# A change to a kernel

A Trainium2 kernel in Tile. Each change is traced through the code before it is run; then its result is given, and at the end why.

## The inputs

From the reference program:

~~~python
D_MODEL = 2048
BATCH = 1
SEQ = 256
DEPTH = 1
NSA_HEADS = 8
NSA_KV_HEADS = 2
NSA_GROUP = NSA_HEADS // NSA_KV_HEADS
HEAD_DIM = 128
NSA_DIM = NSA_HEADS * HEAD_DIM
NSA_KV_DIM = NSA_KV_HEADS * HEAD_DIM
CMP_BLOCK = 32
CMP_STRIDE = 16
SEL_BLOCK = 64
SEL_TOPK = 16
WINDOW = 512
WIN_Q_BLOCK = 128
SEL_Q_BLOCK = 64
ROPE_THETA = 10000.0
FORCE_SCORE = 1e9
DN_HEADS = 8
DN_HEAD_DIM = 128
DN_DIM = DN_HEADS * DN_HEAD_DIM
DN_CHUNK = 64
CONV_K = 4
D_FF = -(-(8 * D_MODEL) // (3 * 256)) * 256
NORM_EPS = 1e-6
NEG_INF = -1e30
IN_SPLITS = (NSA_DIM, 6 * NSA_KV_DIM, 3 * NSA_HEADS, 3 * DN_DIM, DN_DIM, DN_HEADS, DN_HEADS, 2 * D_MODEL)
N_IN = sum(IN_SPLITS)
kernel_name = 'hybrid_nsa_gdn_block'
_drawn_inputs = setup_inputs
def setup_inputs(seed: int = 0) -> dict:
    key = jax.random.key(seed)
    ks = jax.random.split(key, 24)
    def nrm(k, shape, fan_in):
        return jax.random.normal(k, shape, jnp.float32) * fan_in ** -0.5
    def gain(k, shape):
        return 1.0 + 0.02 * jax.random.normal(k, shape, jnp.float32)
    dt = jnp.exp(jax.random.uniform(ks[5], (DEPTH, DN_HEADS), jnp.float32, math.log(1e-3), math.log(1e-1)))
    return {
        'x': jax.random.normal(ks[0], (BATCH, SEQ, D_MODEL), jnp.float32),
        'norm1_w': gain(ks[1], (DEPTH, D_MODEL)),
        'w_in': nrm(ks[2], (DEPTH, D_MODEL, N_IN), D_MODEL),
        'conv_w': nrm(ks[3], (DEPTH, CONV_K, 1, 3 * DN_DIM), CONV_K),
        'a_log': jnp.log(jax.random.uniform(ks[4], (DEPTH, DN_HEADS), jnp.float32, 1.0, 16.0)),
        'dt_bias': dt + jnp.log(-jnp.expm1(-dt)),
        'dn_norm_w': gain(ks[6], (DEPTH, DN_HEAD_DIM)),
        'cmp_pe_k': 0.02 * jax.random.normal(ks[7], (DEPTH, CMP_BLOCK, HEAD_DIM), jnp.float32),
        'cmp_w1_k': nrm(ks[8], (DEPTH, CMP_BLOCK * HEAD_DIM, HEAD_DIM), CMP_BLOCK * HEAD_DIM),
        'cmp_w2_k': nrm(ks[9], (DEPTH, HEAD_DIM, HEAD_DIM), HEAD_DIM),
        'cmp_pe_v': 0.02 * jax.random.normal(ks[10], (DEPTH, CMP_BLOCK, HEAD_DIM), jnp.float32),
        'cmp_w1_v': nrm(ks[11], (DEPTH, CMP_BLOCK * HEAD_DIM, HEAD_DIM), CMP_BLOCK * HEAD_DIM),
        'cmp_w2_v': nrm(ks[12], (DEPTH, HEAD_DIM, HEAD_DIM), HEAD_DIM),
        'w_up_nsa': nrm(ks[13], (DEPTH, NSA_DIM, D_MODEL), NSA_DIM),
        'w_up_dn': nrm(ks[14], (DEPTH, DN_DIM, D_MODEL), DN_DIM),
        'w_o': nrm(ks[15], (DEPTH, D_MODEL, D_MODEL), D_MODEL),
        'norm2_w': gain(ks[16], (DEPTH, D_MODEL)),
        'w_ffn_gate': nrm(ks[17], (DEPTH, D_MODEL, D_FF), D_MODEL),
        'w_ffn_up': nrm(ks[18], (DEPTH, D_MODEL, D_FF), D_MODEL),
        'w_ffn_down': nrm(ks[19], (DEPTH, D_FF, D_MODEL), D_FF),
        'norm_f_w': gain(ks[20], (D_MODEL,)),
    }
def setup_inputs(seed=0):
    import zlib
    import numpy as np
    out = dict(_drawn_inputs(seed))
    spreads = {}
    factors = {'norm1_w': 4.38,
     'dn_norm_w': 8.0,
     'cmp_pe_k': 64.0,
     'cmp_pe_v': 64.0,
     'norm2_w': 13.811,
     'norm_f_w': 8.253}
    for name, (base, spread) in spreads.items():
        noise = np.random.default_rng([zlib.crc32(name.encode()), seed]).standard_normal(out[name].shape)
        drawn = base * np.exp(spread * noise) if base else spread * noise
        out[name] = __import__('jax').numpy.asarray(drawn.astype(out[name].dtype))
    for name, factor in factors.items():
        out[name] = (out[name] * factor).astype(out[name].dtype)
    return out
~~~

## The kernel

This version passes the check below. Parts that the changes do not touch are left out, as marked.

~~~python
import math
from contextlib import ExitStack
import concourse.bass as bass
import concourse.tile as tile
from concourse import mybir
F32 = mybir.dt.float32
F32R = mybir.dt.float32r
I32 = mybir.dt.int32
AF = mybir.ActivationFunctionType
OP = mybir.AluOpType
AX = mybir.AxisListType
P = 128
# ... lines 13 to 15 left out
DFF = 5632
NFG = DFF // 512
SEVEN = (18, 19, 20, 21, 10, 11, 12, 13, 14, 15, 16, 17)
LONE = (2, 4, 6, 8, 10)
WO7 = (0, 2, 4, 6)
EPS = 1e-6
ZW = 4288
XW = (4144, 4112, ZW)
# ... lines 24 to 29 stand in the diff
          ("dnw", 128), ("alog", 8), ("dtb", 8)]
def offsets(table):
    o, d = 0, {}
    for n, w in table:
        d[n] = (o, w)
        o += w
    return d, o
class Arena:
# ... lines 38 to 46 left out
    def alloc(self, shape, segs="m", p=P):
        n = math.prod(shape)
        n = (n + 7) // 8 * 8
        for s in segs:
# ... lines 51 to 53 left out
            for i, (o, m) in enumerate(free):
# ... lines 55 to 58 left out
class Buf:
# ... lines 60 to 68 left out
    def free(self):
        f = self.arena.segs[self.seg][1]
        f.append((self.o, self.n))
# ... lines 72 to 78 left out
class Kern:
# ... lines 80 to 84 left out
    def nm(self, s):
        self.uid += 1
        return f"{s}{self.uid}"
    def add(self, gen, lane=0):
        self.lanes[lane].append(gen)
    def pump(self):
        self.pumps += 1
        for q in self.lanes:
            while q:
                try:
                    next(q[0])
                    break
                except StopIteration:
                    q.pop(0)
    def drain(self):
        while any(self.lanes):
# ... lines 101 to 131 stand in the diff
        hi = self.wp.tile([P, 1024], F32R, tag="hi", bufs=self.NH, name=self.nm("hi"))
        lo = self.wp.tile([P, 1088], F32R, tag="lo", bufs=self.NH, name=self.nm("lo"))
        hv = hi[:, :m * w].rearrange("p (k n) -> p k n", n=w)
        lv = lo[:, o:o + m * w].rearrange("p (k n) -> p k n", n=w)
        with self.tc.high_priority(offset=self.HP):
            nc.scalar.activation(hv, v, AF.Copy)
            nc.vector.tensor_tensor(lv, v, hv.bitcast(F32), op=OP.subtract)
        return hv, lv
    def group(self, srcs, acts, w=512, t_outer=False):
        if t_outer:
            ps = [self.aux("mm")[:], self.aux("mm")[:]]
        else:
            bank = self.pmain.tile([P, 2, 512], F32, tag="mm", name=self.nm("mm"))
            ps = [bank[:, t, :] for t in range(2)]
        n = len(srcs)
        tail = []
        for c, src in enumerate(srcs):
            rv = self.load(src, w)
            for h in range(2):
                hv, lv = self.split(rv[h], w)
                parts = []
                for k in range(2):
                    i = c * 4 + h * 2 + k
                    parts.append((w, acts(i), hv, lv, k, i == 0, i == 4 * n - 1))
                if t_outer and 2 * c + h >= 2 * n - 3:
                    tail += parts
                else:
                    for part in parts:
                        for t in range(2):
                            self.nat_mm(ps[t], t, *part)
                self.pump()
        for t in range(2):
            for part in tail:
                self.nat_mm(ps[t], t, *part)
        return ps
# ... lines 167 to 190 stand in the diff
        for ps in self.chunks_t(srcs, acts):
            pass
        if out is None:
            return ps
        self.nc.scalar.activation(out, ps, AF.Copy)
        return out
    def chunks_t(self, srcs, acts):
        nc = self.nc
        ps = self.pmain.tile([P, 2, 512], F32, tag="mm", name=self.nm("mm"))[:, :, 0:256]
        n = len(srcs)
        for c, src in enumerate(srcs):
            rv = self.load(src, 256, nk=8)
            for h in range(2):
                hv, lv = self.split(rv[h], 256, 16 * self.nudge)
                self.nudge = False
                for p in range(3):
                    for k in range(4):
                        a = acts(c * 8 + h * 4 + k)
                        for f in range(2):
                            nc.tensor.matmul(ps[:, f], (hv, hv, lv)[p][:, k, f * P:f * P + P], a[:, p % 2, :],
                                             start=c + h + p + k == 0, stop=c == n - 1 and h + p + k == 6,
                                             skip_group_check=True)
                self.pump()
            yield ps
# ... lines 215 to 220 left out
    def hilo2(self, hi, lo, v):
        self.pin(self.nc.scalar.activation(hi, v, AF.Copy))
        self.nc.vector.tensor_tensor(lo, v, hi.bitcast(F32), op=OP.subtract)
    def nat_mm(self, ps, t, w, a, hv, lv, k, begin, last):
        nc = self.nc
        o = ps[:, :w]
        sl = slice(t * P, (t + 1) * P)
        nc.tensor.matmul(o, a[:, 0, sl], hv[:, k, :], start=begin, stop=False)
        nc.tensor.matmul(o, a[:, 0, sl], lv[:, k, :], start=False, stop=False)
        nc.tensor.matmul(o, a[:, 1, sl], hv[:, k, :], start=False, stop=last)
    def small(self, shape, name, dt=F32, bufs=None):
        kw = {} if bufs is None else dict(tag=name, bufs=bufs)
        tl = self.sp.tile([P] + list(shape), dt, name=self.nm(name), **kw)
        return tl
    def rsqrt(self, v, shape, tag):
# ... lines 236 to 239 left out
        for _ in range(3):
# ... lines 241 to 244 left out
    def pin(self, ins):
        return self.tc.keep_in_program_order(ins)
    def aux(self, name="aux"):
        return self.paux.tile([P, 512], F32, tag="aux", bufs=3, name=self.nm(name))
# ... lines 249 to 254 left out
    def dn_small(self, ab):
        nc, V = self.nc, self.nc.vector
# ... lines 257 to 259 left out
        T = lambda n: self.small(sh, n)
        x, ax, e, den, s, z, q, r, g = [T("dn" + c) for c in "xaedszqrg"]
        eb = T("eb")
        nc.scalar.activation(eb[:], b, AF.Exp, scale=-1.0)
        V.tensor_scalar(eb[:], eb[:], 1.0, None, op0=OP.add)
        self.beta = T("beta")
# ... lines 266 to 270 left out
        nc.scalar.activation(e[:], ax[:], AF.Exp, scale=-1.0)
# ... lines 272 to 283 left out
        for _ in range(7):
# ... lines 285 to 287 left out
        self.gc = T("gc")
        self.egc = T("egc")
# ... lines 290 to 301 left out
        self.brk = T("brk")
        yield
        for _ in range(3):
# ... lines 305 to 313 left out
        for _ in range(6):
            yield
        order = [(t, hg) for t in range(2) for hg in range(2)]
        for i in range(len(order) + 1):
            if i < len(order):
# ... lines 319 to 321 left out
                if t == 0:
                    self.pin(V.tensor_tensor(self.kd[:, hs], E[:, :, 127], self.gc[:, 0, hs], op=OP.subtract))
                for j in range(4):
                    h = hg * 4 + j
                    self.pin(V.tensor_scalar(E[:, j, :], E[:, j, :], self.gc[:, t, h:h + 1], 0.0, op0=OP.subtract, op1=OP.min))
# ... lines 327 to 335 left out
        V = self.nc.vector
# ... lines 337 to 341 left out
    def conv_taps(self, pre, cT, feat0):
        nc, V = self.nc, self.nc.vector
        cw = self.sm["cw"]
        for f in range(4):
            o = (feat0 + f) * 4
            self.pin(nc.scalar.activation(cT[:, f, :], pre[:, f, 0:256], AF.Copy, scale=cw[:, o:o + 1]))
# ... lines 348 to 355 left out
    def prep_k(self, pre, cT, hg):
        nc, V = self.nc, self.nc.vector
# ... lines 358 to 361 left out
        for t in range(2):
# ... lines 363 to 366 left out
            sq = self.ar.alloc([4, 128], "zyxm")
            nc.scalar.activation(sq.ap, bv, AF.Square)
            V.tensor_reduce(ss[:, t, :], sq.ap, axis=AX.X, op=OP.add)
            sq.free()
            banks.append(bv)
# ... lines 372 to 385 left out
        for _ in range(3):
# ... lines 387 to 400 left out
        nc, V = self.nc, self.nc.vector
# ... lines 402 to 446 left out
        for _ in range(2):
# ... lines 448 to 455 left out
        for _ in range(6):
            yield
    def prep_v(self, pre, cT, hg):
        nc, V = self.nc, self.nc.vector
        yield from self.conv_taps(pre, cT, 16 + hg * 4)
        for _ in range(2):
# ... lines 462 to 472 left out
    def prep_q(self, pre, cT, hg):
        nc, V = self.nc, self.nc.vector
# ... lines 475 to 478 left out
        for t in range(2):
# ... lines 480 to 483 left out
            sq = self.ar.alloc([4, 128], "zyxm")
# ... lines 485 to 491 left out
        for _ in range(3):
# ... lines 493 to 502 left out
        for _ in range(2):
            yield
    def dn_main(self):
        nc, V = self.nc, self.nc.vector
# ... lines 507 to 621 left out
    def dn_norm(self, o, t, hg):
        nc, V = self.nc, self.nc.vector
        hs = slice(hg * 4, hg * 4 + 4)
        sq = self.ar.alloc([4, 128], "xwm")
# ... lines 626 to 638 left out
        nc, V = self.nc, self.nc.vector
# ... lines 640 to 649 left out
        nc.scalar.activation(oh, bv, AF.Copy, scale=self.dnwc[:])
        V.scalar_tensor_tensor(ol, bv, self.dnwc[:], oh.bitcast(F32), op0=OP.mult, op1=OP.subtract)
        o.free()
    def rope(self, x):
        V = self.nc.vector
        t = self.ar.alloc([2, 256], "my")
        lo, hi = slice(0, 64), slice(64, 128)
        c, s = (self.cs[n].unsqueeze(1).to_broadcast([P, 2, 256]) for n in ("rc", "rs"))
        self.pin(V.tensor_tensor(t[lo], x[hi], s[hi], op=OP.mult))
        self.pin(V.tensor_tensor(t[hi], x[lo], s[lo], op=OP.mult))
        yield
        self.pin(V.tensor_tensor(x.ap, x.ap, c, op=OP.mult))
        self.pin(V.tensor_tensor(x.ap, x.ap, t.ap, op=OP.add))
        t.free()
        yield
    def nsa_kv(self):
        nc, V = self.nc, self.nc.vector
# ... lines 667 to 675 left out
        for kind, n in ((0, "pek"), (1, "pev")):
            nc.scalar.activation(KH[:, kind, 1024:1056], self.sm[n], AF.Copy)
            V.tensor_tensor(KH[:, kind, 1056:1088], self.sm[n], KH[:, kind, 1024:1056].bitcast(F32), op=OP.subtract)
# ... lines 679 to 681 left out
        for x in (kc, ks, kw):
            for i, _ in enumerate(self.rope(x)):
# ... lines 684 to 697 left out
        for kind in range(2):
            bank = self.paux.tile([P, 512], F32, tag="acc", bufs=1, name=self.nm("hid"))
            for u in range(2):
                rv = self.load(self.t["w1"][kind * 2 + u], 512)
                for h in range(2):
                    hv, lv = self.split(rv[h], 512)
                    for k in range(2):
                        for q in range(2):
# ... lines 706 to 708 left out
                            nc.tensor.matmul(bank[:68, :256], lhs, hv[:, k, cs], start=p == 0, stop=False)
                            nc.tensor.matmul(bank[:68, :256], lhs, lv[:, k, cs], start=False, stop=p == 15)
                    for _ in range(3):
# ... lines 712 to 725 left out
            nc.scalar.activation(y[:], y[:], AF.Tanh, scale=math.sqrt(2.0 / math.pi))
# ... lines 727 to 731 left out
            if kind == 0:
                nc.tensor.matmul(bank[:, :30], self.sm["w2k"], y[:], start=True, stop=True)
                bv = bank[:, :30].rearrange("p (h c) -> p h c", h=2)
                hi, lo = zk[:, 0, :, 256:271], zk[:, 1, :, 256:271]
                nc.scalar.activation(hi, bv, AF.Copy)
                V.tensor_tensor(lo, bv, hi.bitcast(F32), op=OP.subtract)
            else:
# ... lines 739 to 745 left out
                nc.scalar.activation(vcs[0:15], bank[:15, :256], AF.Copy)
                nc.scalar.activation(vcs[64:79], bank[:15, :256], AF.Copy)
                V.tensor_tensor(vcs[32:47], bank[:15, :256], vcs[0:15].bitcast(F32), op=OP.subtract)
    def nsa_q(self):
        nc, V = self.nc, self.nc.vector
        ar = self.ar
        sg, zk = self.gat, self.zk
        self.pin(nc.scalar.activation(sg[:], sg[:], AF.Exp, scale=-1.0))
# ... lines 754 to 762 left out
        for i, x in enumerate(self.qT4):
# ... lines 764 to 775 left out
        def scores(t, h):
            kvh, nk, j = h // 4, P * (t + 1), h % 4
# ... lines 778 to 780 left out
            s = ar.alloc([2, nk])
# ... lines 782 to 795 left out
            V.tensor_reduce(mx[:], s.ap, axis=AX.X, op=OP.max)
            V.tensor_scalar(mx[:], mx[:], -SCALE, None, op0=OP.mult)
            for br in range(2):
                nc.scalar.activation(s[:, br, :], s[:, br, :], AF.Exp, scale=SCALE, bias=mx[:, br:br + 1], accum_out=sm[:, br:br + 1])
# ... lines 800 to 804 left out
        def cmp_softmax(t, kvh):
# ... lines 806 to 808 left out
            V.tensor_reduce(mx[:], sv, axis=AX.X, op=OP.max)
            V.tensor_tensor(sv, sv, self.bc(mx[:], 15), op=OP.subtract)
            nc.scalar.activation(sv, sv, AF.Exp, scale=SCALE)
            V.tensor_reduce(mx[:], sv, axis=AX.X, op=OP.add)
# ... lines 813 to 816 left out
            hi = pw[:, :, 0:64].rearrange("p j (a n) -> p j a n", a=2)[:, :, :, 0:15]
            nc.scalar.activation(hi, sv.unsqueeze(2).to_broadcast([P, 4, 2, 15]), AF.Copy)
            V.tensor_tensor(pw[:, :, 64:79], sv, pw[:, :, 0:15].bitcast(F32), op=OP.subtract)
# ... lines 820 to 826 left out
        def transp(t, h, s):
# ... lines 828 to 834 left out
            nc.scalar.activation(pt.ap, bv[:, 0:2 * nb, :], AF.Copy)
            s.free()
            return pt
        def values(t, h, pt):
            kvh, nb, j = h // 4, t + 1, h % 4
            if j == 0:
                self.ob = self.paux.tile([P, 512], F32, tag="acc", bufs=1, name=self.nm("oacc"))
# ... lines 842 to 848 left out
        def cmp_values(t, kvh):
# ... lines 850 to 856 left out
            nc.scalar.activation(oh, ov, AF.Copy)
            V.tensor_tensor(ol, ov, oh.bitcast(F32), op=OP.subtract)
        heads = [(t, h) for t in range(2) for h in range(8)]
        ss, pts = {}, {}
        for i in range(len(heads) + 5):
# ... lines 862 to 880 left out
            for _ in range(2):
# ... lines 882 to 884 left out
    def build(self):
        ctx, tc, nc, t = self.ctx, self.tc, self.nc, self.t
        V = nc.vector
        self.NH = 3
        self.nudge = False
        self.HP = 600
        self.wp = ctx.enter_context(tc.tile_pool(name="wp", bufs=3))
# ... lines 892 to 896 left out
        self.pmain = ctx.enter_context(tc.tile_pool(name="pmain", bufs=2, space=bass.MemoryType.PSUM))
        self.paux = ctx.enter_context(tc.tile_pool(name="paux", bufs=1, space=bass.MemoryType.PSUM))
        co, cn = offsets(CONSTS)
        so, sn = offsets(SMALLS)
        kept = self.cp.tile([P, 128], F32, name="ident"), self.cp.tile([P, 16], F32, name="n2t")
        loads = []
        self.ones = self.cp.tile([P, 8], F32, name="ones")
        nc.gpsimd.memset(self.ones[:], 1.0)
# ... lines 905 to 913 stand in the diff
        ap_ = actx.enter_context(tc.tile_pool(name="arena", bufs=1))
        self.ar = Arena()
        main = ap_.tile([P, MAIN], F32, name="main")
        views = []
        for n, (table, total), keep in (("consts", (co, cn), kept[0]), ("smalls", (so, sn), kept[1])):
            k = keep.shape[1]
            rest = ap_.tile([P, total - k], F32, name=n)
            loads += [(keep[:], t[n][:, 0:k]), (rest[:], t[n][:, k:])]
            views.append({m: rest[:, o - k:o - k + w] if o else keep[:] for m, (o, w) in table.items()})
# ... lines 923 to 930 left out
        self.ar.add("z", zs_, ZW)
        self.ar.add("w", ws_, 4096)
        self.dn_done = False
        self.odn = self.onsa = None
        self.kT, self.kdn, self.vb, self.qT, self.attnT = {}, {}, {}, {}, {}
        self.cq = self.small([2, 8], "cq")
        xT = self.ar.alloc([16, 256], "x")
        sq = self.ar.alloc([4, 4, 256], "y")
# ... lines 939 to 953 stand in the diff
                        kt = 4 * c + k
                        nw = n1[:, kt:kt + 1]
# ... lines 956 to 962 stand in the diff
            V.tensor_scalar(v[:], ss, 1.0 / D, EPS, op0=OP.mult, op1=OP.add)
            r = self.rsqrt(v[:], [2], name)
            return r
        def row_bcast(r, name):
            bank = self.aux(name)
            for tt in range(2):
                self.pin(nc.tensor.matmul(bank[:, tt * P:(tt + 1) * P], r[:, tt:tt + 1].to_broadcast([P, P]), self.cs["ident"], start=True, stop=True))
# ... lines 970 to 976 left out
        def evac_zab(g, ps):
            w = ZAB_W[g]
            o = 40 if g == 0 else 0
            z0 = sum(ZAB_W[:g]) + o - 40
            for tt in range(2):
                if g == 0:
                    V.tensor_scalar(ab[:, tt, :], ps[tt][:, 0:16], rstd1[:, tt:tt + 1], None, op0=OP.mult)
# ... lines 984 to 998 stand in the diff
            bank = self.aux("ssx")
            for tt in range(2):
                self.pin(nc.tensor.matmul(bank[:, tt:tt + 1], s1[:, tt * P:(tt + 1) * P], self.ones[:, 0:1], start=True, stop=True))
            v = norm_factor(bank[:, 0:2], "r1")
            V.tensor_copy(rstd1[:], v[:])
            xT.free()
            sq.free()
            evac_zab(0, ps[0])
            yield
            evac_zab(1, ps[1])
# ... lines 1009 to 1013 left out
        ps = self.pair(zab[:2], hact, ZAB_W, first)
        self.add(rms1(ps))
        ps = self.group(zab[2], hact, ZAB_W[2])
        evac_zab(2, ps)
# ... lines 1018 to 1038 left out
        unitsw = [([wo(n, g, c) for c in range(2)], scrW[n, i]) for n in range(2) for i, g in enumerate(WO7)]
        def differ(b):
            self.pin(V.tensor_tensor(b[:, 0], b[:, 2], b[:, 0], op=OP.subtract))
            self.pin(V.tensor_tensor(b[:, 2], b[:, 3], b[:, 2], op=OP.subtract))
            yield
            self.pin(V.tensor_tensor(b[:, 3], b[:, 3], b[:, 0], op=OP.subtract))
            self.pin(V.tensor_tensor(b[:, 1], b[:, 1], b[:, 3], op=OP.subtract))
            yield
        def ahead(rounds, segs):
            for begin, units in rounds:
                while self.pumps < begin:
                    yield
                bufs = self.ar.alloc([len(units), 4, 512], segs)
                for j, (srcs, _) in enumerate(units):
                    for c in range(2):
                        self.pin(nc.scalar.dma_start(bufs[:, j, 2 * c:2 * c + 2], srcs[c]))
                    yield
                    yield
                for _ in range(2):
                    yield
                for j in range(len(units)):
                    yield from differ(bufs[:, j])
                for j, (_, dst) in enumerate(units):
                    yield
                    self.pin(nc.scalar.dma_start(dst, bufs[:, j]))
                for _ in range(3):
                    yield
                bufs.free()
        self.add(ahead([(112, unitsw[1:3]), (131, unitsw[4:6])], "m"), 3)
        self.add(ahead([(101, unitsw[0:1]), (112, unitsw[3:4])], "w"), 4)
        self.kvT = [nsaT(g) for g in range(4)]
        self.add(self.nsa_kv(), 1)
        ps = self.group([t["nsav"][c] for c in range(4)], hact)
        self.vn = [self.ar.alloc([512]) for _ in range(2)]
        for tt in range(2):
            nc.scalar.activation(self.vn[tt].ap, ps[tt], AF.Copy, scale=rstd1[:, tt:tt + 1])
# ... lines 1075 to 1078 left out
        for g in range(16):
# ... lines 1080 to 1082 left out
            mg.append(m)
        self.drain()
        v7 = lambda w: w.rearrange("p (m n) -> p m n", n=P)
        temp = lambda n: pb.tile([P, 512], F32, tag="tmp", bufs=4, name=self.nm(n))[:]
        def sums(blk, s):
            a11, a21, a12, a22 = blk
            V.tensor_tensor(s[0], a21, a22, op=OP.add)
            V.tensor_tensor(s[2], a11, a21, op=OP.subtract)
            V.tensor_tensor(s[1], s[0], a11, op=OP.subtract)
            V.tensor_tensor(s[3], a12, s[1], op=OP.subtract)
        def parts(hi, lo, v):
            nc.scalar.activation(hi, v, AF.Copy)
            V.tensor_tensor(lo, v, hi.bitcast(F32), op=OP.subtract)
        def blocks(hi, lo):
            return [hi[:, m] for m in range(7)], [lo[:, m] for m in range(7)]
        def one_left(v, cuts, s=None):
# ... lines 1099 to 1102 left out
            (hi, lo), put = cuts
            put(hi, lo, 0, 2, z1[:, :, 0])
            put(hi, lo, 2, 3, z1[:, 1, 1].unsqueeze(1))
            yield
            put(hi, lo, 3, 7, s)
            yield
        def put(hi, lo, m0, m1, v):
            parts(hi[:, m0:m1], lo[:, m0:m1], v)
        def staged(b, units, lead):
            for _ in range(lead):
                yield
            for srcs, dst in units:
                for c in range(2):
                    self.pin(nc.scalar.dma_start(b[:, 2 * c:2 * c + 2], srcs[c]))
                for _ in range(6):
# ... lines 1118 to 1121 left out
                for _ in range(3):
# ... lines 1123 to 1127 left out
        def halved(v, own=None, keep=lambda i: i):
            m = v.shape[1]
            if own is not None:
                hi, lo = own[:, 0:1024], own[:, 1024:2048]
            else:
                hi = self.wp.tile([P, 1024], F32R, tag="hi", bufs=self.NH, name=self.nm("hi"))
                lo = self.wp.tile([P, 1088], F32R, tag="lo", bufs=self.NH, name=self.nm("lo"))
            hv = hi[:, :m * 512].rearrange("p (k n) -> p k n", n=512)
            lv = lo[:, :m * 512].rearrange("p (k n) -> p k n", n=512)
            with tc.high_priority(offset=self.HP):
                keep(nc.scalar.activation(hv, v, AF.Copy))
                keep(V.tensor_tensor(lv, v, hv.bitcast(F32), op=OP.subtract))
            return hv, lv
        def chunk(*srcs):
            rv = self.raw()[:].rearrange("p (k n) -> p k n", n=512)
            k = 0
            for src in srcs:
                m = src.shape[1]
                nc.sync.dma_start(rv[:, k:k + m], src)
                k += m
            return rv[:, 0:k]
        def banks(acc, prod):
            begun = set()
            def products(*items, last=()):
                hv, lv = items[0][3]
                for bank, ahi, alo, _, k in items:
                    nc.tensor.matmul(bank, ahi, hv[:, k, :], start=id(bank) not in begun, stop=False)
                    nc.tensor.matmul(bank, alo, hv[:, k, :], start=False, stop=False)
                    begun.add(id(bank))
                for i, (bank, ahi, _, _, k) in enumerate(items):
                    end = any(b is bank for b in last) and all(it[0] is not bank for it in items[i + 1:])
                    nc.tensor.matmul(bank, ahi, lv[:, k, :], start=False, stop=end)
# ... lines 1160 to 1162 left out
            def seven(src, scr, factors, end, wide):
                p1, p5, p6, p7 = prod
                hi, lo = factors
                F = lambda bank, m, w, k: (bank, hi[m], lo[m], w, k)
                w = halved(chunk(src[0]))
                products(F(p1, 0, w, 0), F(acc[0], 1, w, 1), last=(p1,) if end else ())
                self.pump()
                yield
                w = halved(chunk(src[1][:, 1:2], scr[:, 1:2]))
                products(F(acc[1], 6, w, 0), F(acc[2], 2, w, 1))
                self.pump()
# ... lines 1174 to 1177 left out
                def whole():
                    w = halved(chunk(scr[:, 0:4:2]))
                    products(F(p5, 3, w, 0), F(p7, 5, w, 1), last=(p5, p7) if end else ())
                    self.pump()
                for part in (whole, short) if wide else (short, whole):
                    part()
                    yield
            return four, seven
        def early(prod, ys):
            p1, p5, p6, p7 = prod
            u, v, w = temp("u"), temp("v"), temp("w")
            nc.scalar.activation(u, p1, AF.Copy)
# ... lines 1190 to 1222 left out
        def merged(g):
# ... lines 1224 to 1228 left out
            for _ in one_left(v.rearrange("p a b -> p (a b)"), (leftw[WO7.index(g)], put), s.ap):
# ... lines 1230 to 1241 left out
        pb = ctx.enter_context(tc.tile_pool(name="pb", bufs=1, reuse_waits="tile"))
# ... lines 1243 to 1248 left out
        hh = self.four(pb, "h2", "h2", 48, 48)
# ... lines 1250 to 1272 left out
        def later(n, *steps):
            for wait, c in steps:
                for _ in range(wait):
# ... lines 1276 to 1424 left out
        def lefts():
# ... lines 1426 to 1449 left out
            hi, zl, yr = v7(ct_[:, 7168:8064]), v7(z2[:, 3584:4224]), v7(yl[:, 3584:3840])
            left[11] = [hi[:, m] for m in range(7)], [zl[:, m] for m in range(5)] + [yr[:, m] for m in range(2)]
            def put9(hi, lo, m0, m1, v):
                for a, b in ((m0, min(m1, 5)), (max(m0, 5), m1)):
                    if a < b:
                        parts(hi[:, a:b], zl[:, a:b] if b <= 5 else yr[:, a - 5:b - 5], v[:, a - m0:b - m0])
            yield from one_left(own[2], ((hi, None), put9))
# ... lines 1457 to 1460 left out
        def scaled(tt, q, eng, by, weighted=True):
# ... lines 1462 to 1464 left out
            elif eng is nc.scalar:
                self.pin(nc.scalar.activation(y, y, AF.Copy, scale=rf[tt][:]))
# ... lines 1467 to 1469 left out
        b1 = self.pmain.tile([P, 2, 512], F32, tag="mm", name=self.nm("mm"))
        one = [b1[:, 0, :], b1[:, 1, :], self.aux("mm")[:], self.aux("mm")[:]]
        b2 = self.pmain.tile([P, 2, 512], F32, tag="mm", name=self.nm("mm"))
        two = [b2[:, 0, :], b2[:, 1, :], self.aux("mm")[:], self.paux.tile([P, 512], F32, tag="acc", bufs=1, name="mmx")[:]]
        self.add(lefts())
        for p in range(2):
            acc, prod = (one, two) if p == 0 else (two, one)
            def last_half(q, w):
                a, sl = fa[q // 2], slice(P, 2 * P)
                hv, lv = w
                for j, bank in enumerate((acc[3], prod[0])):
                    o, cs = bank[:, 256 * j:256 * j + 256], slice(256 * j, 256 * j + 256)
                    for k in range(2):
                        kk = q % 2 * 2 + k
                        nc.tensor.matmul(o, a[:, 0, kk, sl], hv[:, k, cs], start=j == 1 and k == 0, stop=False)
                        nc.tensor.matmul(o, a[:, 0, kk, sl], lv[:, k, cs], start=False, stop=False)
                        nc.tensor.matmul(o, a[:, 1, kk, sl], hv[:, k, cs], start=False, stop=k == 1)
# ... lines 1487 to 1491 left out
            def plain_unit(q):
                for c in range(2):
                    src = chunk(wd(p, plain[q], c))
                    four_of(q, c, halved(src), last=q == NP - 1)
                    if q or c:
                        self.pump()
# ... lines 1498 to 1522 left out
            def weigh_wf():
                for c in range(2):
                    g = 2 * p + c
                    nc.scalar.activation(wf[g], wf[g], AF.Copy, scale=-0.5)
            if p == 0:
# ... lines 1528 to 1535 left out
                for tt in range(2):
                    for c in range(2):
                        y = ys[2 * tt + c]
                        sv, part = sst[:, tt:tt + 1], ssf[:, tt, c:c + 1]
                        V.tensor_tensor(y, acc[2 * tt + c], y, op=OP.add)
                        nc.scalar.activation(junk, y, AF.Square, scale=D ** -0.5, accum_out=part)
                        V.tensor_scalar(sv, part, sv if c else EPS, None, op0=OP.add)
                ys0 = ys
                def weighted():
                    for _ in range(6):
# ... lines 1546 to 1563 left out
            pin(nc.scalar.activation(u, p1, AF.Copy))
# ... lines 1565 to 1580 left out
            def square(i, g, cols=slice(0, 512)):
                part = ssf[:, i // 2, g:g + 1]
                pin(nc.scalar.activation(junk[:, cols], ys[i][:, cols], AF.Square, scale=D ** -0.5, accum_out=part))
                return part
            def more(tt, part):
                sv = sst[:, tt:tt + 1]
                pin(V.tensor_scalar(sv, part, sv, None, op0=OP.add))
            def factor(tt, part):
                sv = sst[:, tt:tt + 1]
                root = self.small([1], f"root{tt}")
                pin(nc.scalar.activation(root[:], part, AF.Sqrt, bias=sv))
                rf[tt] = r = self.small([1], f"rf{tt}")
                more(tt, part)
# ... lines 1594 to 1610 left out
            part = square(0, 0)
            more(0, part)
            part = square(1, 1)
            pin(V.tensor_tensor(ys[3], u, ys[3], op=OP.add))
            pin(V.tensor_tensor(ys[2], u, ys[2], op=OP.add))
            factor(0, part)
# ... lines 1617 to 1623 left out
            part = square(3, 0, a)
# ... lines 1625 to 1627 left out
            more(1, part)
            part = square(3, 1, b)
            factor(1, part)
# ... lines 1631 to 1634 left out
def host_consts(np):
    f = np.float32
    i = np.arange(P)
    ident = np.eye(P, dtype=f)
    utri = (i[:, None] <= i[None, :]).astype(f)
    offmask = (i[:, None] // 32 < i[None, :] // 32).astype(f)
    cm = np.where(i[None, :] <= i[:, None], 0.0, NEG).astype(f)
    sel = np.zeros((P, 2, 2, 15), f)
# ... lines 1643 to 1648 left out
    sel = sel.reshape(P, 60)
    tok = i[:, None, None] + P * np.arange(2)[None, :, None]
    end = np.arange(15)[None, None, :] * 16 + 31
    cmpm = np.where(end <= tok, 0.0, NEG).astype(f).reshape(P, 30)
    anyv = (tok[:, :, 0] >= 31).astype(f)
    inv = f(1.0) / (10000.0 ** (np.arange(0, P, 2) / P)).astype(f)
    ang = (np.arange(S, dtype=f)[:, None] * inv[None, :]).astype(f)
    cos, sin = np.cos(ang).astype(f), np.sin(ang).astype(f)
    rc = np.concatenate([cos, cos], axis=1).T
    rs = np.concatenate([sin, -sin], axis=1).T
    d = dict(ident=ident, utri=utri, offmask=offmask, cm=cm, sel=sel, cmpm=cmpm, anyv=anyv, rc=rc, rs=rs)
    return np.ascontiguousarray(np.concatenate([d[n] for n, _ in CONSTS], axis=1))
def pack(inp):
    import numpy as np
    C = np.ascontiguousarray
    def tiles(w, width):
        K, N = w.shape
        n, nk = N // width, 8 if width == 256 else 4
        c = K // (nk * P)
        return C(w.reshape(c, nk, P, n, width).transpose(3, 0, 2, 1, 4)).reshape(n * c, P, nk, width)
    x = np.asarray(inp["x"])[0]
    w = np.asarray(inp["w_in"])[0]
    g = lambda n: np.asarray(inp[n])[0]
    out = {}
    out["xT"] = C(x.T.reshape(16, P, S).transpose(1, 0, 2))
    out["x"] = C(x.reshape(2, P, D).transpose(1, 0, 2))
    zab = np.concatenate([w[:, 6680:6696], w[:, 2560:2584], w[:, 5656:6680]], axis=1)
    c0 = 0
    for i, n in enumerate(ZAB_W):
        out[f"zab{i}"] = tiles(zab[:, c0:c0 + n], n)
        c0 += n
    out["wdn"] = tiles(np.concatenate([w[:, 3608:5656], w[:, 2584:3608]], axis=1), 256)
    kv = [w[:, 1024 + 256 * i:1280 + 256 * i] for i in range(6)]
    out["nsa"] = tiles(np.concatenate([kv[0], kv[1], kv[2], kv[4], w[:, 0:1024]], axis=1), 256)
    out["nsav"] = tiles(np.concatenate([kv[3], kv[5]], axis=1), 512)
    out["wmg"] = tiles(np.concatenate([w[:, 8744:10792], w[:, 6696:8744]], axis=1), 256)
# ... lines 1685 to 1687 left out
    fg = tiles(g("w_ffn_gate"), 256).reshape(2 * NFG, 1, 2, P, 8, 256)
    fu = tiles(g("w_ffn_up"), 256).reshape(2 * NFG, 1, 2, P, 8, 256)
    out["wfg"] = np.concatenate([fg, fu], axis=1).reshape(NFG * 8, P, 8, 256)
    out["wd"] = tiles(g("w_ffn_down"), 512)
    w1 = [g("cmp_w1_k"), g("cmp_w1_v")]
    out["w1"] = C(np.stack([a.reshape(2, 2, 8, P, P).transpose(1, 3, 2, 0, 4) for a in w1]).reshape(4, P, 4, 512))
    rep = lambda v: np.broadcast_to(v[None, :], (P, v.shape[0]))
    d = dict(
        cw=g("conv_w")[:, 0, :].reshape(4, 24, P).transpose(2, 1, 0).reshape(P, 96),
# ... lines 1697 to 1703 stand in the diff
    return out
def kernel(**inputs):
    import numpy as np
    import concourse.bacc as bacc
    from concourse.bass_utils import run_bass_kernel_spmd
    nc = bacc.Bacc("TRN2", target_bir_lowering=False, num_devices=1)
    arrays, aps = {}, {}
    for name, a in pack(inputs).items():
# ... lines 1712 to 1717 left out
    return r.results[0]["out_y"].reshape(1, S, D)
~~~

## The check

Each version is built for the chip and then run in the instruction-level simulator with its race detector on. The run must end, and the outputs must be finite and agree with the reference within bounds. A version can fail by a data race, a semaphore race, a deadlock, NaN or inf, wrong values, a read of memory that it has not written, or a refusal by the build. The simulator fills memory that was never written with NaN and refuses most reads of bytes that still belong to an earlier tile. Tile gives a tile its slot at its first write; tiles of one tag take their slots in the order in which the code first writes them, while other ready work may be reordered; a deadlock over slots is found when the kernel is built. The race detector takes semaphore waits and drains, with what follows from them, as order. Queue order serves between TensorE's matmuls and transposes, except in the row-tile case below; on another engine it does not order a compute instruction's write after an earlier compute instruction's read, whatever the distance. It also counts as data races, when nothing orders them, two engines on one PSUM bank and 32-partition quadrant, reads included; two matmuls from different row tiles of one tiling mode into one bank and quadrant; and two Pool instructions in which different Q7 cores both read or both write the same 16 partitions, the cores being counted from each operand's start partition. A wait on an engine's compute instruction covers its earlier compute instructions. Most reads of SBUF or PSUM bytes last written under another tensor's name are refused, padding included.

## Change 1, to the kernel above

~~~diff
--- before.py
+++ after.py
@@ -24,6 +24,7 @@
 NEG = -1e30
 SCALE = 128 ** -0.5
 ZAB_W = [354, 354, 356]
+LEAD = 272 + ZAB_W[0] + ZAB_W[1]
 CONSTS = [("ident", 128), ("utri", 128), ("offmask", 128), ("cm", 128), ("sel", 60), ("cmpm", 30),
           ("anyv", 2), ("rc", 256), ("rs", 256)]
 SMALLS = [("n2", 16), ("cw", 96), ("pek", 32), ("pev", 32), ("w2k", 128), ("w2v", 128),
@@ -101,31 +102,49 @@
             self.pump()
     def raw(self):
         return self.wp.tile([P, 1024], F32, tag="raw", bufs=6, name=self.nm("raw"))
-    def load(self, src, w, nk=4, parts=None):
+    def load(self, src, w, nk=4):
         nc = self.nc
         m = nk // 2
         rv = [self.raw()[:, :m * w].rearrange("p (k n) -> p k n", n=w) for _ in range(2)]
-        if parts:
-            for i, (k0, k1) in enumerate(parts):
-                self.on_load(k0, k1)
-                h = k0 // m
-                (nc.scalar if i < 2 else nc.sync).dma_start(rv[h][:, k0 - m * h:k1 - m * h, :], src[:, k0:k1, :])
-        else:
-            for h in range(2):
-                nc.sync.dma_start(rv[h], src[:, m * h:m * h + m, :])
+        for h in range(2):
+            nc.sync.dma_start(rv[h], src[:, m * h:m * h + m, :])
         return rv
-    def split_one(self, rv, w, h, ahead):
-        nc = self.nc
-        hi = self.wp.tile([P, 1024], F32R, tag="hi", bufs=self.NH, name=self.nm("hi"))
-        lo = self.wp.tile([P, 1088], F32R, tag="lo", bufs=self.NH, name=self.nm("lo"))
-        hv = hi[:, :2 * w].rearrange("p (k n) -> p k n", n=w)
-        lv = lo[:, :2 * w].rearrange("p (k n) -> p k n", n=w)
-        with self.tc.high_priority(offset=self.HP):
-            for k in range(2):
-                self.pin(nc.scalar.activation(hv[:, k, :], rv[h][:, k, :], AF.Copy))
-                ahead(2 * h + k)
-                self.pin(nc.vector.tensor_tensor(lv[:, k, :], rv[h][:, k, :], hv[:, k, :].bitcast(F32), op=OP.subtract))
-        return hv, lv
+    def lead(self, first, ps, ws, acts):
+        nc, src, n1, prep = self.nc, first.src, first.n1, first.prep0
+        at = (0, 16, 272, 272 + ws[0], LEAD)
+        raws = []
+        for k in range(4):
+            r = self.raw()
+            for o, e in ((0, at[3]), (at[3], LEAD)) if k == 0 else ((16, LEAD),):
+                nc.sync.dma_start(r[:, o:e], src[k][:, o:e])
+            raws.append(r)
+        first.load(1)
+        halves = {}
+        for k in range(4):
+            r = raws[k]
+            n, x = r[:, 0:16] if k == 0 else n1[:], r[:, 16:272]
+            if k % 2 == 0:
+                for g in range(2):
+                    halves[g] = [self.wp.tile([P, c], F32R, tag=v, bufs=self.NH, name=self.nm(v))[:, :2 * ws[g]].rearrange("p (k n) -> p k n", n=ws[g])
+                                 for v, c in (("hi", 1024), ("lo", 1088))]
+            with self.tc.high_priority(offset=self.HP):
+                if k:
+                    prep(k, n, x)
+                for g in range(2):
+                    w = r[:, at[2 + g]:at[3 + g]]
+                    hi, lo = (v[:, k % 2] for v in halves[g])
+                    self.pin(nc.scalar.activation(hi, w, AF.Copy))
+                    if k == 0 and g == 0:
+                        prep(k, n, x)
+                        self.pin(nc.scalar.activation(n1[:], n, AF.Copy))
+                    self.pin(nc.vector.tensor_tensor(lo, w, hi.bitcast(F32), op=OP.subtract))
+            a = acts(k)
+            for g in range(2):
+                for p in range(3):
+                    for t in range(2):
+                        nc.tensor.matmul(ps[g][t][:, :ws[g]], a[:, p == 1, t * P:(t + 1) * P], halves[g][p // 2][:, k % 2], start=k + p == 0, stop=False)
+                if k % 2:
+                    self.pump()
     def split(self, v, w, o=0):
         nc = self.nc
         m = v.shape[1]
@@ -167,24 +186,22 @@
     def pair(self, srcs, acts, ws, first):
         bank = self.pmain.tile([P, 2, 512], F32, tag="mm", name=self.nm("mm"))
         ps = [[self.aux("mm")[:], self.aux("mm")[:]], [bank[:, t, :] for t in range(2)]]
+        self.lead(first, ps, ws, acts)
         n = len(srcs[0])
-        for c in range(n):
+        for c in range(1, n):
             for g in range(2):
-                w, lead = ws[g], c == 0 and g == 0
-                rv = self.load(srcs[g][c], w, parts=[(0, 1), (1, 2), (2, 4)] if lead else None)
-                if g == (c == 0) and c + 1 < n:
+                w = ws[g]
+                rv = self.load(srcs[g][c], w)
+                if g and c + 1 < n:
                     first.load(c + 1)
                 for h in range(2):
-                    if lead:
-                        hv, lv = self.split_one(rv, w, h, first.prep0)
-                    else:
-                        if g == 0:
-                            first.prep(c, h)
-                        hv, lv = self.split(rv[h], w)
+                    if g == 0:
+                        first.prep(c, h)
+                    hv, lv = self.split(rv[h], w)
                     for k in range(2):
                         i = c * 4 + h * 2 + k
                         for t in range(2):
-                            self.nat_mm(ps[g][t], t, w, acts(i), hv, lv, k, i == 0, i == 4 * n - 1)
+                            self.nat_mm(ps[g][t], t, w, acts(i), hv, lv, k, False, i == 4 * n - 1)
                     self.pump()
         return ps
     def group_t(self, srcs, acts, out=None):
@@ -905,9 +922,8 @@
         warm = self.cp.tile([P, 8], F32, name="warm")
         nc.scalar.activation(warm[:], self.ones[:], AF.Copy)
         n1 = self.cp.tile([P, 16], F32, name="n1t")
-        nc.sync.dma_start(n1[:], t["n1"])
         idle = self.aux("idle")
-        for _ in range(9):
+        for _ in range(7):
             self.pin(nc.tensor.matmul(idle[:, :128], self.ones[:, 0:1].to_broadcast([P, P]), self.ones[:, 1:2].to_broadcast([P, P]), start=True, stop=True))
         actx = ExitStack()
         MAIN = 12288
@@ -939,15 +955,16 @@
         self.cp.tile([P, 72], F32, name="pad")
         hh = self.four(self.hp, "a", "hh", 16, 0)
         class First:
+            src = t["lead"]
             def load(_, c):
-                if c:
-                    nc.sync.dma_start(xT[:, 4 * c:4 * c + 4, :], t["xT"][:, 4 * c:4 * c + 4, :])
-            def part(_, k0, k1):
-                nc.sync.dma_start(xT[:, k0:k1, :], t["xT"][:, k0:k1, :])
-            def prep0(_, k):
-                nw, hi, lo = n1[:, k:k + 1], hh[0][:, 0, k, :], hh[0][:, 1, k, :]
-                self.pin(V.tensor_scalar(hi, xT[:, k, :], nw, None, op0=OP.mult))
-                self.pin(V.scalar_tensor_tensor(lo, xT[:, k, :], nw, hi.bitcast(F32), op0=OP.mult, op1=OP.subtract))
+                nc.sync.dma_start(xT[:, 4 * c:4 * c + 4, :], t["xT"][:, 4 * c:4 * c + 4, :])
+            def prep0(_, k, n, x):
+                nw, hi, lo = n[:, k:k + 1], hh[0][:, 0, k, :], hh[0][:, 1, k, :]
+                if k:
+                    self.pin(nc.scalar.activation(hi, x, AF.Copy, scale=nw))
+                else:
+                    self.pin(V.tensor_scalar(hi, x, nw, None, op0=OP.mult))
+                self.pin(V.scalar_tensor_tensor(lo, x, nw, hi.bitcast(F32), op0=OP.mult, op1=OP.subtract))
             def prep(_, c, h):
                 with tc.high_priority(offset=self.HP):
                     for k in (2 * h, 2 * h + 1):
@@ -956,7 +973,7 @@
                         nc.scalar.activation(hh[c][:, 0, k, :], xT[:, kt, :], AF.Copy, scale=nw)
                         V.scalar_tensor_tensor(hh[c][:, 1, k, :], xT[:, kt, :], nw, hh[c][:, 0, k, :].bitcast(F32), op0=OP.mult, op1=OP.subtract)
         first = First()
-        self.on_load = first.part
+        first.n1 = n1
         hact = lambda k: hh[k // 4][:, :, k % 4, :]
         def norm_factor(ss, name):
             v = self.small([2], name + "v")
@@ -984,15 +1001,17 @@
                     V.tensor_scalar(self.gat[:, tt, :], ps[tt][:, 16:40], rstd1[:, tt:tt + 1], None, op0=OP.mult)
                 nc.scalar.activation(self.zs[:, tt, z0:z0 + w - o], ps[tt][:, o:w], AF.Silu, scale=rstd1[:, tt:tt + 1])
         def squares():
-            for c in range(4):
+            for i in range(4):
                 for _ in range(3):
                     yield
-                if c == 2:
+                if i == 2:
+                    first.load(0)
                     for dst, src in loads:
                         self.pin(nc.sync.dma_start(dst, src))
-                self.pin(nc.scalar.activation(sq[:, c], xT[:, 4 * c:4 * c + 4, :], AF.Square))
-                if c:
-                    V.tensor_tensor(sq[:, 0], sq[:, 0], sq[:, c], op=OP.add)
+                c = (i + 1) % 4
+                self.pin(nc.scalar.activation(sq[:, i], xT[:, 4 * c:4 * c + 4, :], AF.Square))
+                if i:
+                    V.tensor_tensor(sq[:, 0], sq[:, 0], sq[:, i], op=OP.add)
         def rms1(ps):
             s1 = sq[:, 1, 0, :]
             V.tensor_reduce(s1, sq[:, 0].rearrange("p k n -> p n k"), axis=AX.X, op=OP.add)
@@ -1697,7 +1716,8 @@
         n2=g("norm2_w").reshape(16, P).T,
         pek=g("cmp_pe_k").T, pev=g("cmp_pe_v").T, w2k=g("cmp_w2_k"), w2v=g("cmp_w2_v"),
         dnw=rep(g("dn_norm_w")), alog=rep(g("a_log")), dtb=rep(g("dt_bias")))
-    out["n1"] = C(g("norm1_w").reshape(16, P).T)
+    n1 = g("norm1_w").reshape(16, P).T
+    out["lead"] = C(np.stack([np.concatenate([n1, out["xT"][:, k], out["zab0"][0][:, k], out["zab1"][0][:, k]], axis=1) for k in range(4)]))
     out["smalls"] = C(np.concatenate([d[n] for n, _ in SMALLS], axis=1))
     out["consts"] = host_consts(np)
     out["wf"] = C(rep(np.asarray(inp["norm_f_w"])))
~~~

### Trace

1. The diff, in order.
- `LEAD = 272 + 354 + 354 = 980`.
- `load` loses `parts`, and `split_one` goes. `lead` is new: tags `raw` (6 slots), `hi` and `lo` (3 each), the four `ps` banks, `n1`, and `hh[0]`.
- `pair` calls `lead`, then loops c = 1..3. The fetch of the next xT chunk moves to `if g and c + 1 < n`.
- The DMA of `n1` goes, and the idle matmuls drop from 9 to 7.
- `First` has `src`, an unconditional `load`, and a `prep0` that takes `n, x`.
- `squares` visits chunks in the order 1, 2, 3, 0, with `first.load(0)` at i = 2.
- `pack` replaces `n1` by `lead`.

2. Packed layout. `tiles(zab, 354)` gives [4, 128, 4, 354], so `out["zab0"][0][:, k]` is [128, 354]. A lead row is 16 + 256 + 354 + 354 = 980 columns, and the stack is [4, 128, 980]. `at = (0, 16, 272, 626, 980)`. For k = 0 the DMAs cover 0:626 and 626:980. For k = 1..3 one DMA covers 16:980. A raw tile holds 1024 columns. Reads are `r[:, 0:16]` only at k = 0, x at 16:272, and weights at 272:626 and 626:980. Every one of these bytes is written under its raw tile's name before use.

3. Who writes `n1`? At k = 0, g = 0, `nc.scalar.activation(n1[:], n, AF.Copy)` writes all 16 columns from raw 0. The k = 0 prep itself reads `n = r[:, 0:16]`, and k = 1..3 read `n1[:]` later in program order. Tile derives the semaphore between writer and reader, so the removed DMA is replaced. Operands are SBUF F32 with a [P,1] scale, which ScalarE takes as a per-partition pointer.

4. Slots of `hi`. k = 0 takes slots 0 and 1, each a view [128, 2, 354], 708 of 1024 columns. k = 1 fills the second half of each. k = 2 takes slot 2 for g = 0 and slot 0 for g = 1. The latter waits on the k = 1 matmuls of g = 0, which are earlier in the code and depend on nothing later. `lo` runs the same way with 1088 columns. Raw tiles 0..3 occupy four of six slots. c = 1 takes the other two for g = 0, and then slots freed by the lead reads. No cycle appears.

5. Matmuls. p = 0 is a-hi × w-hi, p = 1 is a-lo × w-hi (`p == 1` indexes 1), and p = 2 is a-hi × w-lo. That is the same product set as `nat_mm`. `start=k + p == 0` is true once for each of the four banks, and each `ps[g][t]` is its own 2 KiB bank. By the Trainium skill's PSUM page, the first matmul clears the bank's bits and later ones accumulate. Then `begin` is False for c = 1..3, and `last` is at i = 15. The accumulation is sound. Each bank's 354 columns fit in 512.

6. `prep0` writes `hh[0][:, 0, k, :]` and `[:, 1, k, :]` for k = 0..3 before `acts(k)` reads them. The values come from the raw tile's x, so xT chunk 0 is not needed here.

7. Pump count. In `lead` the pump sits inside `for g`, under `if k % 2`. It therefore runs at (k=1,g=0), (k=1,g=1), (k=3,g=0) and (k=3,g=1): pumps 1 to 4. Chunk c = 1 gives g=0 h=0,1: pumps 5, 6; and g=1: pumps 7, 8. Chunk c = 2 gives g=0: pumps 9, 10; and g=1: pumps 11, 12. Chunk c = 3 gives pumps 13 to 16. The old loop also had 16, so later thresholds such as 101 are unmoved.

8. `squares` against the loads: is each chunk fetched before its square is traced? Each pump advances a lane's head generator by one `next`. Pumps 1, 2 and 3 stop at the three yields of i = 0. Pump 4 runs body i = 0 and stops at the first yield of i = 1. Bodies then fall at pumps 4, 7, 10 and 13.
- i = 0, pump 4, chunk 1: `first.load(1)` was issued at the head of `lead`. Written.
- i = 1, pump 7, chunk 2: `first.load(2)` is issued at c = 1, g = 1, before its h loop, and pump 7 is h = 0 of that loop. Written, with no pump to spare.
- i = 2, pump 10, chunk 3: `first.load(3)` is issued at c = 2, g = 1, before pump 11. Pump 10 is c = 2, g = 0, h = 1. The read comes first.
- i = 3, pump 13, chunk 0: `first.load(0)` is issued at pump 10. Written.

9. Does anything else write xT columns 12:16 before pump 10? The printed writers are `First.load` and nothing more. `prep(3, h)` only reads and runs in c = 3. The buffer is fresh from `self.ar.alloc([16, 256], "x")`. The old code issued `load(c + 1)` at g = 0 for c ≥ 1 and read chunk 3 at pump 13, so both the move to g = 1 and the new chunk order take slack away. Tile orders by traced program order, so `activation(sq[:, 2], xT[:, 12:16, :], AF.Square)` becomes a read with no earlier write, and the DMA of chunk 3 is made to wait for it.

10. Where is `squares` added? That line is among those left out (1009 to 1013). `rms1` is added after `pair` and needs the sums. With `squares` heading its lane from the start, pump 10 stands. Only a generator ahead of it or a prior delay would shift it, and none is printed.

11. Effect. `sq[:, 2]` would be the square of memory never written, which the simulator fills with NaN. It then goes into `sq[:, 0]`, the row sums and `rstd1`. The fault is the read itself, and NaN downstream is its consequence.

12. Weighing. Layout, slots, PSUM groups and the `n1` handover close. The read of xT chunk 3 one pump ahead of its DMA is fixed by trace order, so it holds on every schedule. The forecast is a read of unwritten memory, with NaN as its alternative face, and the unseen add line as the remaining doubt.

Verdict before the run: it reads memory that it has not written, or goes out of bounds (chance of passing: 20 in 100).

### Result

The version read memory that it had not written, or went out of bounds.

~~~text
RuntimeError: Attempt to read data for sbuf tensor xs_99 (id: 14) accessed memory that's uninitialized
~~~

## Trying a fix

Steps 8 and 9 found this fault. The message's `xs_99` is likely the buffer of segment "x", which holds `xT`; its id 14 places nothing. `first.load(3)` must be traced before pump 10. Fetching at `g == 0` supplies that, keeps the new square order, and gives chunk 2 slack too.

~~~diff
--- before.py
+++ after.py
@@ -193,5 +193,5 @@
                 w = ws[g]
                 rv = self.load(srcs[g][c], w)
-                if g and c + 1 < n:
+                if g == 0 and c + 1 < n:
                     first.load(c + 1)
                 for h in range(2):
~~~

Chunk 2 is now fetched before pump 5 and read at pump 7; chunk 3 is fetched before pump 9 and read at pump 10. Chunk 0 still arrives through `first.load(0)` before pump 13. No slot or pump count changes. The left-out line that adds `squares`, and a race or wrong value that the stopped run hid, remain as risks. Both look small. Chance of passing: 88 in 100.

The patched version passed the check.

The run confirms that tracing `first.load(3)` before pump 9 removes the unwritten read and that no other fault that the check finds was hidden behind it; the patched version was not run on a chip. It is a cure, since the write now comes first. It gives up the change's fetch at g = 1, behind that chunk's weight loads. The order of chunks in `squares` is another place to mend: chunk 3 could be squared at pump 13 (not run).

## Why change 1 failed

Tile takes order from the trace, so a DMA traced after a read can only follow it. The rule that a read needs an earlier traced write is the check's. In the earlier kernel two things protected chunk 3: `load(3)` was issued at g = 0 of c = 2, and the chunk was squared at pump 13. By the code a chip would also square stale bytes into `rstd1`, so it would be harmed (not run).

The trace in hindsight. The forecast was right. Step 8 decided it, and its pump count holds on a recount: four pumps in `lead` and four in each of c = 1 to 3, sixteen in all. Step 10 rested on the left-out lines where `squares` is added, and the results agree with its assumption that the generator heads its lane from the start. The message settles that the checker stops at the read itself, so the NaN of step 11 is never reached. The patched version keeps the bodies at pumps 4, 7, 10 and 13 and moves only the fetches of chunks 2 and 3.

To carry over. When a change moves a load within a loop whose pumps drive a generator, or reorders what the generator reads, count the pumps for every chunk, and check that each load is issued before the pump that reads it.
